# A change to a kernel

A Trainium2 kernel in raw Bass. Each change is traced through the code before it is run; then its result is given, and at the end why.

## The inputs

From the reference program:

~~~python
D_MODEL = 1024
BATCH = 1
SEQ = 256
DEPTH = 2
N_A_LAYERS = max(1, DEPTH // 2)
N_B_LAYERS = DEPTH - N_A_LAYERS
D_RNN = 1536
N_RNN_BLOCKS = 16
RNN_BLOCK = D_RNN // N_RNN_BLOCKS
CONV_WIDTH = 4
RGLRU_C = 8.0
D_FF = -(-8 * D_MODEL // (3 * 256)) * 256
N_HEADS = 16
N_KV_GROUPS = 4
HEADS_PER_GROUP = N_HEADS // N_KV_GROUPS
D_QK = 96
D_V = 64
ROPE_DIMS = D_QK // 4
ROPE_THETA = 500000.0
CMP_BLOCK = 32
CMP_STRIDE = 16
CMP_HIDDEN = 256
SEL_BLOCK = 64
SEL_TOPK = 8
WINDOW = 512
Q_BLOCK = 128
N_BRANCH = 3
EPS = 1e-6
DEPTH_2 = 1
CHUNK = 64
N_PREV_CHUNKS = 8
BAND = (N_PREV_CHUNKS + 1) * CHUNK
HEAD_DIM = 64
H_A = 8
H_B = 4
V_DIM_B = 2 * HEAD_DIM
W_A = H_A * HEAD_DIM
QK_B = H_B * 2 * HEAD_DIM
W_B = H_B * V_DIM_B
REL_CLIP = 128
N_REL = 2 * REL_CLIP + 1
ROT_DIM = HEAD_DIM // 4
D_FF_2 = 4 * D_MODEL
LN_EPS = 1e-5
RMS_EPS = 1e-5
NEG_INF = -1e30
DEEPNORM_ALPHA = (2.0 * DEPTH_2) ** 0.25
DEEPNORM_BETA = (8.0 * DEPTH_2) ** -0.25
N_GATES = 2
def setup_inputs(seed=0):
    out = dict(first_inputs(seed))
    for name, value in second_inputs(seed + 1).items():
        if name != "x":
            out[name + "_2"] = value
    return out
def setup_inputs(seed=0):
    import zlib
    import numpy as np
    out = dict(_drawn_inputs(seed))
    spreads = {}
    factors = {'norm_g': 3.971,
     'a_conv_b': 3.758,
     'a_b_ra': 8.0,
     'a_b_ix': 8.0,
     'kv_norm_g': 8.0,
     'cmp_pos_k': 8.0,
     'cmp_pos_v': 12.178,
     'b_gate_bias': 52.41,
     'b_gate_2': 6.33,
     'rel_bias_2': 2.995,
     'lambda_q1_2': 8.0,
     'lambda_k1_2': 8.0,
     'lambda_q2_2': 46.568,
     'lambda_k2_2': 36.936,
     'subln_g_2': 5.672,
     'ln1_b_2': 2.708,
     'ln2_b_2': 2.798}
    for name, (base, spread) in spreads.items():
        noise = np.random.default_rng([zlib.crc32(name.encode()), seed]).standard_normal(out[name].shape)
        drawn = base * np.exp(spread * noise) if base else spread * noise
        out[name] = __import__('jax').numpy.asarray(drawn.astype(out[name].dtype))
    for name, factor in factors.items():
        out[name] = (out[name] * factor).astype(out[name].dtype)
    return out
~~~

## The kernel

This version passes the check below. Parts that the changes do not touch are left out, as marked.

~~~python
from contextlib import ExitStack
import numpy as np
import concourse.bass as bass
from concourse import mybir
from concourse.alu_op_type import AluOpType as ALU
ACT = mybir.ActivationFunctionType
AX_X = mybir.AxisListType.X
F32 = mybir.dt.float32
F32R = mybir.dt.float32r
BF16 = mybir.dt.bfloat16
I32 = mybir.dt.int32
P = 128
S = 256
NT = S // P
D = 1024
KD = D // P
# ... lines 17 to 19 left out
RB = 96
# ... lines 21 to 26 left out
H1, G1, DQK, DV = 16, 4, 96, 64
ROT1 = 24
# ... lines 29 to 34 stand in the diff
LAM_INIT = 0.2
EPS2 = 1e-5
# ... lines 37 to 40 left out
N_RAW, N_SPLIT = 4, 3
# ... lines 42 to 65 left out
SIGNALS = (
    "rounded", "low_done", "unit_used", "gates_zeroed",
    "half_set", "consts_cast", "added", "squared", "stat_done", "rstd_done", "zn_act", "zn_dve",
    "turned", "xt_hi", "xt_lo", "q_turned", "in_hi", "in_lo", "x2_hi", "x2_lo", "acc_done", "scaled", "spread", "rep",
    "rep_read",
    "zero_pad", "xb_made", "tap0", "conv", "ch_made", "xc_ready", "gelu", "gates_done", "sig_r", "sig_i", "gated",
# ... lines 72 to 78 stand in the diff
    "bias_masked", "angle", "sined", "rope2", "lam_sums", "lam_exp", "small_done", "x2_ready", "qk_made",
    "rot2", "pair_turned", "pair_dve", "scored2", "nmax2", "probs2", "mixed2", "p2_turned", "pT2", "valued2",
# ... lines 81 to 84 left out
def build(nc, a, out):
    with ExitStack() as top:
        def sb(name, shape, dt, stack=top):
            return stack.enter_context(nc.sbuf_tensor(name, shape, dt))
        def semaphore(name):
            return top.enter_context(nc.semaphore(name))
        sig = {name: semaphore(name) for name in SIGNALS}
# ... lines 92 to 95 left out
        s_gb1 = semaphore("gate_bias_landed")
# ... lines 97 to 118 left out
        rstd = sb("rstd", [P, 8], F32)
# ... lines 120 to 125 left out
        banks = [top.enter_context(nc.psum_tensor(f"bank{i}", [P, 512], F32)) for i in range(8)]
        ph = ExitStack()
# ... lines 128 to 134 left out
        yy = xb[:, :, 0:S]
# ... lines 136 to 142 stand in the diff
        w2v = sb("w2v", [P, 2, DV], F32, ph)
        pos_k = sb("pos_k", [DQK, CB], F32, ph)
        pos_v = sb("pos_v", [P, CB // 2], F32, ph)
# ... lines 146 to 157 stand in the diff
        pT = [sb(f"pT{i}", [P, 512], F32, ph) for i in range(NB1)]
        o1 = sb("o1", [P, NT, H1 * DV], F32, ph)
        nm1 = sb("nm1", [P, NT, H1, 2], F32, ph)
        dn1 = sb("dn1", [P, NT, H1, 2], F32, ph)
        rd1 = sb("rd1", [P, NT, H1, 2], F32, ph)
        ph.close()
        ph = ExitStack()
# ... lines 165 to 178 left out
        va = sb("va", [P, NT, WA], F32, p2)
        qb = zn[:, :, 0:WA]
        kb = zn[:, :, WA:2 * WA]
        vb = sb("vb", [P, NT, WA], F32, p2)
# ... lines 183 to 201 left out
        ident = c_("ident", P)
        work_f = flat(work[:, :, :])
        units, U = [], {}
        def add_w(key, src3):
            U[key] = len(units)
            units.append(("w", src3))
        def rows(w, k0, nk, c0, nc_):
            return w[k0 * P:(k0 + nk) * P, c0:c0 + nc_].rearrange("(k p) n -> p k n", p=P)
# ... lines 210 to 232 left out
        for s_ in range(4):
            for k0 in (0, 4):
                add_w(("kv", s_, k0 // 4), rows(a["kv_w"], k0, 4, 512 * s_, min(512, KV - 512 * s_)))
# ... lines 236 to 251 stand in the diff
                add_w(("slab2", s_, k0 // 4), rows(w_in2, k0, 4, c0, 512))
        for u in range(8):
            add_w(("gates2", u), rows(w_in2, 0, KD, 6 * WA + 256 * u, 256))
        for c0 in range(2):
# ... lines 256 to 261 left out
        def gate_pieces(g, slot):
            base, first = (0, 256, 640), (0, 0, P)
            res = []
            for m, w in enumerate((a["a_w_ra"], a["a_w_ix"])):
                for b in range(GRP):
                    r0 = RB * b
                    while r0 < RB * (b + 1):
# ... lines 269 to 273 left out
                        r0 = r1
            return res
        def pair_pieces(what, slot):
            w, k0, c0, n = what
# ... lines 278 to 282 left out
        def width(u):
            kind, src = units[u]
            if kind == "gates":
                return 1792, P
            return (UNIT, P) if kind == "pair" else (src.shape[1] * src.shape[2], src.shape[0])
        raw_at, at = {}, [0] * N_RAW
        for u in range(NU):
# ... lines 290 to 298 stand in the diff
            return (sig["acc_done"], 3 * i + b + 1) if b < 3 else (sig["unit_used"], ACC_LAST[i] + 1)
        tiles = {(0, 0): 0, (0, 1): 1, (1, 0): 2, (1, 1): 3, (1, 2): 4, (2, 1): 5, (2, 2): 6}
        rnn_uses = [(kind, n, j) for kind, n in order0 for j in range(3 if kind == "g" else 1)]
        rnn_place = {use: x_ for x_, use in enumerate(rnn_uses)}
# ... lines 303 to 314 left out
        for i in range(NS1 + 4):
# ... lines 316 to 320 left out
            if i >= 4 and steps[i - 4][2] == 3:
                t, g, _ = steps[i - 4]
# ... lines 323 to 359 left out
        def sync_program(sp):
# ... lines 361 to 363 left out
            for u, (kind, src) in enumerate(units):
# ... lines 365 to 375 left out
                else:
                    p_, k_, n_ = src.shape
# ... lines 378 to 385 left out
        def gpsimd_program(pool):
# ... lines 387 to 408 left out
            pool.dma_start(gb[:, :], a["gate_bias"][0:1, :].to_broadcast([P, 3 * H1])).then_inc(s_gb1, 16)
            pool.dma_start(w2k[:, :, :], a["cmp_w2_k"].rearrange("(m p) n -> p m n", p=P)).then_inc(s_w2, 16)
            pool.dma_start(w2v[:, :, :], a["cmp_w2_v"].rearrange("(m p) n -> p m n", p=P)).then_inc(s_w2, 16)
# ... lines 412 to 423 stand in the diff
            pool.dma_start(pos_i[:, :], a["positions"]).then_inc(s_b2, 16)
            for i, nm in enumerate(("lambda_q1_2", "lambda_k1_2", "lambda_q2_2", "lambda_k2_2")):
                pool.dma_start(lamv[:, i, :], a[nm][0:1, :].to_broadcast([P, HD])).then_inc(s_b2, 16)
            pool.dma_start(subg[:, :], a["subln_g_2"][0:1, :].to_broadcast([P, 2 * HD])).then_inc(s_b2, 16)
# ... lines 428 to 440 left out
        def tensor_program(pe):
            def mm(out_, lhs, rhs, start, stop):
                return pe.matmul(out_, lhs, rhs, start=start, stop=stop, skip_group_check=True)
            def tr(out_, x, n=P):
                return pe.transpose(out_, x, ident[0:n, 0:n])
            def take(key):
                u = U[key]
                pe.wait_ge(sig["low_done"], u + 1)
                return whi[u % N_SPLIT], wlo[u % N_SPLIT]
            def three(out_, stat_, mov, cols_s, cols_m, start, stop):
                (sh, sl), (mh_, ml_) = stat_, mov
                mm(out_, cols_s(sh), cols_m(mh_), start, False)
                mm(out_, cols_s(sh), cols_m(ml_), False, False)
                return mm(out_, cols_s(sl), cols_m(mh_), False, stop)
# ... lines 455 to 612 left out
            def project_pieces(s_, key, xh, xl, w, banks_, waits, after=None, aside=None):
                for hf in range(2):
                    hi, lo = take((*key, hf))
                    for t, bk in enumerate(banks_):
                        if hf == 0:
                            for wait in waits[t]:
                                pe.wait_ge(*wait)
                        m = piece(banks[bk][:, 0:w], t, hf, hi, lo, xh, xl, w, after, aside)
                        if t == 1:
                            m.then_inc(sig["unit_used"], 1)
                        elif hf == 1:
                            m.then_inc(sig["slab_t0"], 1)
                        yield
            def slab_done(s_):
                return [(sig["slab_act"], s_ + 1)], [(sig["slab_dve"], s_ + 1)]
            def kv_slab(s_):
                waits = {0: ([], []), 1: ([], [(sig["added"], 8)]), 2: slab_done(0),
                         3: ([(sig["x2_lo"], 8)], [(sig["x2_lo"], 8)])}[s_]
                for _ in project_pieces(s_, ("kv", s_), xth, xtl, min(512, KV - 512 * s_), SLAB_BANKS[s_], waits,
                                        1 if s_ == 0 else None, opening(1, 1) if s_ == 0 else None):
                    pass
            def keys_T(off, n_out, waits, bks, twice=False):
                for g, bk in zip((0, 2), bks):
                    for wait in waits[g // 2]:
                        pe.wait_ge(*wait)
                    dh = n_out // 2 if twice else n_out
# ... lines 639 to 654 stand in the diff
            hidT = work_f[:, 2 * CH:2 * CH + 4 * G1 * NC].rearrange("p (x h c) -> p x h c", x=2, h=2)
            vcs = [kv[:, x_, 0:2 * 4 * DV].rearrange("p (g j v) -> p g j v", g=2, j=4) for x_ in range(NT)]
            pc = work_f[:, 1024:2048].rearrange("p (t h c) -> p t h c", t=NT, h=H1)
            pcT = work_f[:, 0:1024].rearrange("p (t g s) -> p t g s", t=NT, g=G1)
            def hidden(n):
# ... lines 660 to 679 left out
                m.then_inc(sig["unit_used"], 1)
            def hidden_T(x_):
                bk = 2 + x_
                pe.wait_ge(sig["hid"], x_ + 1)
                for h_ in range(2):
# ... lines 685 to 692 stand in the diff
                next(q_parts)
                next(q_parts)
            def heads_T(t, g, bank, signal):
                for j in range(4):
                    h = 4 * g + j
# ... lines 698 to 706 stand in the diff
            def scores_c(g, slots):
                for t, slot in enumerate(slots):
                    if g == 0:
                        pe.wait_ge(sig["kc"], 1)
# ... lines 711 to 733 left out
            m.then_inc(sig["kc_made"], 1)
            load_c(0, (0, 2), [(sig["keys_act"], 4), (sig["hidT"], 1)])
            q_unit()
            hidden(5)
            scores_c(0, (0, 1))
# ... lines 739 to 761 stand in the diff
                    load_c(2, (7, 0), [b7_before[("c", 2)], (sig["headsc_dve"], 2)])
# ... lines 763 to 785 left out
            def load_group(k):
                t, g, _ = steps[4 * k]
# ... lines 788 to 794 stand in the diff
                t, g, j = steps[i]
                k, nk, bk, slot = i // 4, P * (t + 1), s_bank[i % 3], (i // 4) % 4
# ... lines 797 to 800 left out
                elif i == 2:
                    pe.wait_ge(sig["slab_act"], 7)
# ... lines 803 to 811 left out
            def weights_T(i):
                t, g, j = steps[i]
                bk = t_bank[i % 2]
                if i >= 2:
                    pe.wait_ge(sig["pT_dve"] if i % 2 else sig["pT_act"], i // 2)
# ... lines 817 to 823 stand in the diff
                m.then_inc(sig["p_turned"], 1)
            def values1(i):
                t, g, j = steps[i]
                k = i // 4
                bk = k % 2
# ... lines 829 to 854 left out
            for t in range(NT):
                pe.wait_ge(sig["o_added"], max(o_at[(t, g)] for g in range(G1)))
                for k in range(KD):
# ... lines 858 to 860 left out
                    if t == NT - 1:
                        m.then_inc(sig["turned"], 1)
            for u4 in range(4):
                hi, lo = take(("w_o", u4))
                if u4 == 0:
                    pe.wait_ge(sig["xt_lo"], 2 * KD)
                accumulate(2, hi, lo, xth, xtl, 2 * u4, u4 == 0, u4 == 3,
# ... lines 868 to 878 stand in the diff
                project_T(hi, lo, QK_BANK[u4], xth, xtl).then_inc(sig["unit_used"], 1)
                if u4 == 0:
                    pe.wait_ge(sig["half_set"], 2)
                    pe.wait_ge(sig["spread"], 1)
                    mm(banks[0][:, 0:S], ones[:, :], rot_tmp[:, 0, 0:S], True, True).then_inc(sig["rep"], 1)
            def pair_T(src, pair, n):
                if n == 0:
                    pe.wait_ge(sig["qk_made"], 4)
# ... lines 887 to 889 left out
                for j in range(2):
                    for t in range(NT):
                        h = 2 * pair + j
# ... lines 893 to 904 stand in the diff
            def gates_b(c):
                u8, j = c // 2, c % 2
                hi, lo = take(("gates2", u8))
                bank = gate2_bank(c)
# ... lines 909 to 915 stand in the diff
                    pe.wait_ge(sig["gate2_read"], c - 2)
                m = project_T(hi, lo, bank, xth, xtl, chunks=(j,), offs=(0,))
                m.then_inc(sig["unit_used"] if j else sig["gate2_done"], 1)
            def scores2(i):
                kind, h, t = steps2[i]
                nk = P * (t + 1)
                if kind == "a":
                    bk = s2_banks(i)[0]
# ... lines 924 to 930 stand in the diff
                    mm(banks[bk][:, 0:nk], qaT[r0:r0 + HD, h // 2, P * t:P * (t + 1)],
                       kaT[r0:r0 + HD, h // 2, 0:nk], True, True).then_inc(sig["scored2"], 1)
# ... lines 933 to 935 left out
                for s2 in range(2):
                    r0 = HD * s2
# ... lines 938 to 955 left out
            def values2(i):
                kind, h, t = steps2[i]
                pe.wait_ge(sig["pT2"], i + 1)
# ... lines 959 to 970 stand in the diff
                m.then_inc(sig["valued2"], 1)
# ... lines 972 to 1020 left out
        def scalar_program(act):
            own = Steps(sig["act_own"])
            split_next = [0]
            def fn(out_, x, func, bias=0.0, scale=1.0, accum=None):
                return act.activation(out_, x, func, bias=bias, scale=scale, accum_out=accum)
            def split_ahead(key, beyond=2):
                while split_next[0] <= min(U[key] + beyond, NU - 1):
                    u = split_next[0]
                    split_next[0] += 1
                    n, np_ = width(u)
                    act.wait_ge(raw_landed[u % N_RAW], raw_at[u])
                    if u >= N_SPLIT:
                        act.wait_ge(sig["unit_used"], u - N_SPLIT + 1)
                    act.copy(whi[u % N_SPLIT][0:np_, 0:n], raw[u % N_RAW][0:np_, 0:n]).then_inc(sig["rounded"], 1)
# ... lines 1035 to 1235 left out
            def keys_T(n_, dst, n_out, bk):
                act.wait_ge(sig["keys_turned"], 2 * n_ + 1)
                act.copy(dst, banks[bk][0:n_out, :].rearrange("p (g s) -> p g s", g=2)).then_inc(sig["keys_act"], 1)
# ... lines 1239 to 1242 left out
            hid = work_f[0:G1 * NC, 0:2 * CH].rearrange("p (x n) -> p x n", x=2)
# ... lines 1244 to 1258 left out
            def hidden(n):
                split_ahead(("hid", n))
                if n in (3, 5):
                    x_ = n // 2 - 1
                    act.wait_ge(sig["unit_used"], U[("hid", n)] + 1)
                    act.wait_ge(sig["bv_split"], 2)
                    fn(hid[:, x_, :], banks[2 + x_][0:G1 * NC, 0:CH], ACT.Gelu_apprx_tanh).then_inc(sig["hid"], 1)
            def q_unit(c):
                s_, hf = c // 2, c % 2
                split_ahead(("q", s_, hf))
                if hf:
# ... lines 1270 to 1276 stand in the diff
                if g >= 2:
                    act.wait_ge(sig["scored_c"], 2 * g)
                act.copy(qT[slot][:, :, :],
                         banks[bank][0:DQK, :].rearrange("p (h s) -> p h s", h=4)).then_inc(sig["headsc_act"], 1)
# ... lines 1281 to 1289 left out
            q_unit(3)
            hidden(4)
            load_c(0, 2, 1)
# ... lines 1293 to 1300 stand in the diff
                if r in (0, 2):
                    load_c(2 + r // 2, 0, 3)
                elif r == 6:
                    act.wait_ge(sig["pc_shift"], 1)
                    fn(pcv, pcv, ACT.Exp).then_inc(sig["pc_exp"], 1)
# ... lines 1306 to 1368 left out
            def slab2(s_, dst, scale):
                split_ahead(("slab2", s_, 0))
                yield
                yield
                split_ahead(("slab2", s_, 1))
                act.wait_ge(sig["slab_t0"], s_ + 1)
                act.wait_ge(sig["scaled"], 2)
# ... lines 1376 to 1382 stand in the diff
                if u4 == 0:
# ... lines 1384 to 1392 stand in the diff
                    split_ahead(("gates2", u8))
                act.wait_ge(sig["gate2_read"], c + 1)
                fn(gT[:, c, :], gT[:, c, :], ACT.Sigmoid, bias=v_("bgate", c)).then_inc(sig["gate2_sig"], 1)
            def softmax2(i):
# ... lines 1397 to 1405 left out
                c0 = HA + 2 * h
# ... lines 1407 to 1456 left out
        def vector_program(dve):
# ... lines 1458 to 1461 left out
            def ts(out_, x, s1, s2, op0, op1=ALU.bypass):
                return dve.tensor_scalar(out_, x, s1, s2, op0, op1)
            def stt(out_, x, s, y, op0, op1):
                return dve.scalar_tensor_tensor(out_, x, s, y, op0, op1)
            def split_ahead(key, beyond=2):
                while split_next[0] <= min(U[key] + beyond, NU - 1):
                    u = split_next[0]
                    split_next[0] += 1
                    n, np_ = width(u)
                    r, h, l = raw[u % N_RAW][0:np_], whi[u % N_SPLIT][0:np_], wlo[u % N_SPLIT][0:np_]
                    dve.wait_ge(sig["rounded"], u + 1)
                    tt(l[:, 0:n], r[:, 0:n], h[:, 0:n].bitcast(F32), ALU.subtract).then_inc(sig["low_done"], 1)
# ... lines 1474 to 1564 left out
            dve.tensor_copy(ident_b[:, :], c_("ident", P)).then_inc(sig["consts_cast"], 1)
# ... lines 1566 to 1680 left out
            def keys_T(n_, dst, n_out, bk):
                dve.wait_ge(sig["keys_turned"], 2 * n_ + 2)
                dve.tensor_copy(dst, banks[bk][0:n_out, :].rearrange("p (g s) -> p g s",
                                                                     g=2)).then_inc(sig["keys_dve"], 1)
# ... lines 1685 to 1702 left out
            kview = lambda o: kv[:, :, o:o + G1 * DQK].rearrange("p t (g d) -> p t g d", g=G1)
            hidT = work_f[:, 2 * CH:2 * CH + 4 * G1 * NC].rearrange("p (x h c) -> p x h c", x=2, h=2)
# ... lines 1705 to 1711 stand in the diff
            sum_k = work_f[0:DQK, 0:n_k].rearrange("p (l g c) -> p g c l", g=G1, c=NC)
            kl = kcmpT.rearrange("p g (c l) -> p g c l", l=CS)
            dve.wait_ge(sig["keys_act"], 1)
            dve.wait_ge(sig["keys_dve"], 1)
# ... lines 1716 to 1727 left out
            sum_v = work_f[:, 0:n_v].rearrange("p (k g c) -> p g c k", g=G1, c=NC)
# ... lines 1729 to 1732 left out
            for odd in range(2):
                ps_ = slice(DV * odd, DV * odd + DV)
# ... lines 1735 to 1740 left out
            for i in range(2):
                dve.wait_ge(sig["bv_round"], i + 1)
                tt(flat(htl[i][:, :, :])[:, 0:half_v], work_f[:, half_v * i:half_v * (i + 1)],
                   flat(hth[i][:, :, :])[:, 0:half_v].bitcast(F32), ALU.subtract).then_inc(sig["bv_split"], 1)
            dve.wait_ge(sig["slab_act"], 2)
            dve.wait_ge(sig["slab_dve"], 2)
            rope(kview(off_ks), G1, ROT1, tc1, ts1).then_inc(sig["rope_done"], 1)
            kv_slab(3)
            dve.wait_ge(sig["slab_act"], 4)
            dve.wait_ge(sig["slab_dve"], 4)
            dve.wait_ge(sig["rope_done"], 1)
# ... lines 1752 to 1760 stand in the diff
                if hf:
# ... lines 1762 to 1768 stand in the diff
                if g >= 2:
# ... lines 1770 to 1774 left out
                dve.wait_ge(sig["rope_done"], 2)
# ... lines 1776 to 1790 left out
            dve.wait_ge(sig["kc_made"], 1)
            dve.tensor_copy(kcT[:, :], banks[1][0:DQK, 0:G1 * NC]).then_inc(sig["kc"], 1)
            load_c(0, 0, 0)
            q_unit(4)
            split_ahead(("hid", 5))
# ... lines 1796 to 1817 stand in the diff
                [P, NT, H1, NC])
            nmax, den, wgt = scl[:, 0], scl[:, 1], scl[:, 2]
            wide = lambda x: x[:, :, :, None].to_broadcast([P, NT, H1, NC])
# ... lines 1821 to 1895 left out
            def values1(i):
# ... lines 1897 to 1905 left out
                src = banks[(i // 4) % 2][:, :].rearrange("p (h b v) -> p h b v", h=4, b=2)
# ... lines 1907 to 1981 left out
            tt(rot_tmp[:, 0, 0:S].rearrange("p (t q) -> p t q", t=NT), ident[:, None, :].to_broadcast([P, NT, P]),
               rstd[:, 0:NT, None].to_broadcast([P, NT, P]), ALU.mult).then_inc(sig["spread"], 1)
            def slab2(s_, dst, scale):
                split_ahead(("slab2", s_, 0))
                yield
                yield
                split_ahead(("slab2", s_, 1))
                yield
                dve.wait_ge(sig["unit_used"], U[("slab2", s_, 1)] + 1)
# ... lines 1991 to 1997 stand in the diff
                if u4 == 0:
# ... lines 1999 to 2006 left out
                stt(dst[:, pair, :], banks[QK_BANK[u4]][:, :].rearrange("p (c s) -> p c s", c=2),
                    (RS, 1.0)[u4 // 2], rep[:, None, :].to_broadcast([P, 2, S]), ALU.mult,
                    ALU.mult).then_inc(sig["qk_made"], 1)
# ... lines 2010 to 2012 left out
                                banks[7][:, :].rearrange("p (h s) -> p h s", h=2)).then_inc(sig["pair_dve"], 1)
# ... lines 2014 to 2034 stand in the diff
            def gates_b(c):
# ... lines 2036 to 2039 left out
                else:
                    dve.wait_ge(sig["unit_used"], U[("gates2", u8)] + 1)
                tt(gT[:, c, :], banks[gate2_bank(c)][:, 0:S], rep[:, :], ALU.mult).then_inc(sig["gate2_read"], 1)
            def softmax2(i):
# ... lines 2044 to 2054 left out
                c0 = HA + 2 * h
# ... lines 2056 to 2068 left out
            def values2(i):
                kind, h, t = steps2[i]
                if kind == "a" and h == HA - 1:
                    bk = t
# ... lines 2073 to 2218 left out
~~~

## The check

Each version is built for the chip and then run in the instruction-level simulator with its race detector on. The run must end, and the outputs must be finite and agree with the reference within bounds. A version can fail by a data race, a semaphore race, a deadlock, NaN or inf, wrong values, a read of memory that it has not written, or a refusal by the build. The simulator fills memory that was never written with NaN and refuses most reads of bytes that still belong to an earlier tile. The race detector takes semaphore waits and drains, with what follows from them, as order. Queue order serves between TensorE's matmuls and transposes, except in the row-tile case below; on another engine it does not order a compute instruction's write after an earlier compute instruction's read, whatever the distance. It also counts as data races, when nothing orders them, two engines on one PSUM bank and 32-partition quadrant, reads included; two matmuls from different row tiles of one tiling mode into one bank and quadrant; and two Pool instructions in which different Q7 cores both read or both write the same 16 partitions, the cores being counted from each operand's start partition. A wait on an engine's compute instruction covers its earlier compute instructions. Most reads of SBUF or PSUM bytes last written under another tensor's name are refused, padding included.

## Change 1, to the kernel above

~~~diff
--- before.py
+++ after.py
@@ -29,6 +29,7 @@
 KV = 3 * G1 * (DQK + DV)
 CB, CS, CH = 32, 16, 256
 NC = (S - CB) // CS + 1
+QW = (H1 * DQK + 3 * H1) // 4
 HA, HB, HD = 8, 4, 64
 WA = HA * HD
 ROT2 = 16
@@ -72,7 +73,7 @@
     "lam_log", "decay", "exps", "sq_in", "sqrts", "scanned", "made", "p_round", "p_ready",
     "gate_up", "act_gate", "h_made", "h_turned", "h_round", "h_split",
     "slab_t0", "slab_act", "slab_dve", "keys_turned", "keys_act", "keys_dve", "sum_k", "bk_round", "bk_split",
-    "sum_v", "bv_round", "bv_split", "rope_done", "vc_zero", "pc_zero", "hid", "hid_turned", "hidT", "kc_made", "kc",
+    "sum_v", "bv_round", "bv_split", "rope_done", "vc_zero", "pc_zero", "v_twice", "hT_zero", "hid", "hid_turned", "hidT", "kc_made", "kc",
     "headsc_turned", "headsc_act", "headsc_dve", "q_rot", "scored_c", "g1_sum", "vc_made", "vc", "gates1",
     "heads_turned", "heads_act", "heads_dve", "scored", "nmax", "probs", "p_turned", "pT_act", "pT_dve", "valued",
     "pc_masked", "pc_shift", "pc_exp", "pc_done", "pc_turned", "pcT", "valued_c", "o_added",
@@ -136,7 +137,7 @@
         ph.close()
         ph = ExitStack()
         kv = sb("kv", [P, NT, KV], F32, ph)
-        q = sb("q", [P, NT, H1 * DQK], F32, ph)
+        q = sb("q", [P, NT, 4 * QW], F32, ph)
         gb = sb("gb", [P, 3 * H1], F32, ph)
         gt = sb("gt", [P, NT, 3 * H1], F32, ph)
         w2k = sb("w2k", [P, 2, DQK], F32, ph)
@@ -146,12 +147,16 @@
         kT = sb("kT", [DQK, G1, 2, S], F32, ph)
         kcT = sb("kcT", [DQK, G1 * NC], F32, ph)
         qT = [sb(f"qT{i}", [DQK, 4, P], F32, ph) for i in range(4)]
+        v_twice = q[:, :, :].rearrange("p t n -> p (t n)")[:, 2 * G1 * S:3 * G1 * S].rearrange("p (t n) -> p t n", t=NT)
         scl = sb("scl", [P, 8, NT, H1], F32, ph)
         q2 = ExitStack()
         x2h = sb("x2h", [P, KD, S], F32R, q2)
         x2l = sb("x2l", [P, KD, S], F32R, q2)
-        bkh = sb("bkh", [DQK, CB, G1 * NC], F32R, q2)
-        bkl = sb("bkl", [DQK, CB, G1 * NC], F32R, q2)
+        q3 = ExitStack()
+        bkh = sb("bkh", [DQK, CB, G1 * NC], F32R, q3)
+        bkl = sb("bkl", [DQK, CB, G1 * NC], F32R, q3)
+        q3.close()
+        hidT4 = sb("hidT4", [P, 2, G1, 4, 32], F32, q2)
         q2.close()
         NB1 = 4
         pb = [sb(f"pb{i}", [P, 512], F32, ph) for i in range(NB1)]
@@ -236,16 +241,16 @@
         cmp_w = [a["cmp_w1_k"][l0 * DQK:(l0 + 8) * DQK, :].rearrange("(l d) n -> d l n", d=DQK)
                  for l0 in range(0, CB, 8)]
         cmp_w += [rows(a["cmp_w1_v"], k0, 8, 0, CH) for k0 in (0, 8)]
-        for c, src in enumerate(cmp_w):
-            add_w(("hid", c), src)
-            add_w(("q", c // 2, c % 2), rows(a["b_w_q"][0], 4 * (c % 2), 4, 512 * (c // 2), 512))
-        add_w(("gates1",), rows(a["b_w_q"][0], 0, KD, H1 * DQK, 3 * H1))
+        for c in range(8):
+            if c < 6:
+                add_w(("hid", c), cmp_w[c])
+            add_w(("q", c // 2, c % 2), rows(a["b_w_q"][0], 4 * (c % 2), 4, QW * (c // 2), QW))
         for u in range(4):
             add_w(("w_o", u), rows(a["b_w_o"][0], 2 * u, 2, 0, D))
         ffn_units(1, a["ffn_w_gu"][1], a["ffn_w_down"][1], FF1, True)
         w_in2 = a["w_in_2"][0]
-        for s_, c0 in ((7, 2 * WA), (8, 3 * WA), (9, 4 * WA), (10, 5 * WA)):
-            if s_ == 8:
+        for s_, c0 in ((8, 2 * WA), (9, 3 * WA), (10, 4 * WA), (11, 5 * WA)):
+            if s_ == 9:
                 for u in range(4):
                     add_w(("qa", u), rows(w_in2, 0, KD, 256 * u, 256))
             for k0 in (0, 4):
@@ -290,9 +295,9 @@
             at[u % N_RAW] += 16 * n_pieces(u)
             raw_at[u] = at[u % N_RAW]
         BANK_ORDER = (4, 5, 6, 7, 0, 1, 2, 3)
-        SLAB_BANKS = ((4, 5), (2, 3), (4, 5), (6, 7), (4, 5), (6, 7), (4, 5))
+        SLAB_BANKS = ((4, 5), (2, 3), (4, 5), (6, 7), (4, 5), (6, 7), (4, 5), (6, 7))
         QK_BANK = (2, 3, 6, 7)
-        SLAB2_BANKS = {7: (4, 5), 8: (2, 3), 9: (2, 3), 10: (2, 3)}
+        SLAB2_BANKS = {8: (4, 5), 9: (2, 3), 10: (2, 3), 11: (2, 3)}
         ACC_LAST = [U[("rnn_out", 5)], U[("down", 0, 10)], U[("w_o", 3)], U[("down", 1, 10)], U[("mix", 3)],
                     U[("down", 2, 15)]]
         def acc_wait(i, b):
@@ -412,12 +417,20 @@
             pool.dma_start(pos_k[:, :], a["pos_k"]).then_inc(s_w2, 16)
             pool.dma_start(pos_v[:, :], a["pos_v"]).then_inc(s_w2, 16)
             root(3)
+            pool.wait_ge(sig["slab_act"], 2)
+            pool.wait_ge(sig["slab_dve"], 2)
+            for t in range(NT):
+                pool.tensor_copy(v_twice[:, t, :].rearrange("p (g r v) -> p g r v", g=G1, r=2),
+                                 kv[:, t, G1 * DQK:G1 * (DQK + DV)].rearrange("p (g v) -> p g v", g=G1)[:, :, None, :]
+                                 .to_broadcast([P, G1, 2, DV])).then_inc(sig["v_twice"], 1)
             pool.wait_ge(sig["keys_act"], 2)
             pool.wait_ge(sig["keys_dve"], 2)
             pool.memset(kv[:, :, 0:2 * 4 * DV], 0.0).then_inc(sig["vc_zero"], 1)
             pc = work_f[:, 1024:2048].rearrange("p (t h c) -> p t h c", t=NT, h=H1)
             pool.wait_ge(sig["bv_split"], 2)
             pool.memset(pc[:, :, :, NC:32], 0.0).then_inc(sig["pc_zero"], 1)
+            pool.wait_ge(sig["unit_used"], U[("hid", 3)] + 1)
+            pool.memset(hidT4[:, :, :, :, NC:32], 0.0).then_inc(sig["hT_zero"], 1)
             root(4)
             pool.wait_ge(sig["added"], 12)
             pool.dma_start(bc[:, 0, :], a["final_g"][None, :].to_broadcast([P, D])).then_inc(s_fg, 16)
@@ -639,16 +652,15 @@
                     for j in range(2):
                         for t in range(NT):
                             src = kv[:, t, off + (g + j) * dh:off + (g + j + 1) * dh]
-                            at = lambda r0: banks[bk][r0:r0 + dh, S * j + P * t:S * j + P * (t + 1)]
-                            m = tr(at(0), src)
                             if twice:
-                                m = mm(at(dh), src, ident, True, True)
+                                src = v_twice[:, t, n_out * (g + j):n_out * (g + j + 1)]
+                            m = tr(banks[bk][0:n_out, S * j + P * t:S * j + P * (t + 1)], src)
                     m.then_inc(sig["keys_turned"], 1)
             kv_slab(0)
             kv_slab(1)
             keys_T(0, DQK, [[(sig["x2_lo"], 12), (sig["slab_act"], 1), (sig["slab_dve"], 1)], [(sig["x2_lo"], 16)]], (0, 1))
             kv_slab(2)
-            keys_T(G1 * DQK, P, [[(sig["keys_act"], 1), (sig["slab_act"], 2), (sig["slab_dve"], 2)], [(sig["keys_dve"], 1)]],
+            keys_T(G1 * DQK, P, [[(sig["keys_act"], 1), (sig["v_twice"], 2)], [(sig["keys_dve"], 1)]],
                    (0, 1), twice=True)
             kv_slab(3)
             hid = work_f[0:G1 * NC, 0:2 * CH].rearrange("p (x n) -> p x n", x=2)
@@ -685,8 +697,8 @@
                     m = tr(banks[bk][:, G1 * NC * h_:G1 * NC * (h_ + 1)], hid[:, x_, P * h_:P * (h_ + 1)], n=G1 * NC)
                 m.then_inc(sig["hid_turned"], 1)
             def q_all():
-                for s_ in range(3):
-                    yield from project_pieces(4 + s_, ("q", s_), x2h, x2l, 512, SLAB_BANKS[4 + s_],
+                for s_ in range(4):
+                    yield from project_pieces(4 + s_, ("q", s_), x2h, x2l, QW, SLAB_BANKS[4 + s_],
                                               slab_done(2 + s_))
             q_parts = q_all()
             def q_unit():
@@ -698,9 +710,8 @@
                     m = tr(banks[bank][0:DQK, P * j:P * (j + 1)], q[:, t, DQK * h:DQK * (h + 1)])
                 m.then_inc(signal, 1)
             def load_c(g, bks, waits):
-                s_ = (0, 1, 2, 2)[g]
-                pe.wait_ge(sig["slab_act"], 5 + s_)
-                pe.wait_ge(sig["slab_dve"], 5 + s_)
+                pe.wait_ge(sig["slab_act"], 5 + g)
+                pe.wait_ge(sig["slab_dve"], 5 + g)
                 for t in range(NT):
                     pe.wait_ge(*waits[t])
                     heads_T(t, g, bks[t], sig["headsc_turned"])
@@ -739,23 +750,15 @@
             load_c(1, (0, 2), [(sig["headsc_dve"], 1), (sig["headsc_act"], 1)])
             q_unit()
             hidden_T(1)
-            hi, lo = take(("gates1",))
-            wg = [x[:, 0:KD * 3 * H1].rearrange("p (k n) -> p k n", n=3 * H1) for x in (hi, lo)]
-            pe.wait_ge(sig["slab_act"], 6)
-            for t in range(NT):
-                for k in range(KD):
-                    m = three(banks[6][:, 3 * H1 * t:3 * H1 * (t + 1)], (x2h, x2l), wg,
-                              lambda x: x[:, k, P * t:P * (t + 1)], lambda w: w[:, k, :], k == 0, k == KD - 1)
-            m.then_inc(sig["unit_used"], 1)
+            q_unit()
             pe.wait_ge(sig["headsc_act"], 2)
             pe.wait_ge(sig["hidT"], 2)
-            for p4 in range(4):
-                ps_ = slice(32 * p4, 32 * p4 + NC)
-                for g in range(G1):
-                    for h_ in range(2):
-                        m = mm(banks[2][ps_, DV * g:DV * (g + 1)], hidT[:, 1, h_, NC * g:NC * (g + 1)], w2v[:, h_, :],
-                               h_ == 0, h_ == 1)
-                m.then_inc(sig["vc_made"], 1)
+            for g in range(G1):
+                for h_ in range(2):
+                    m = mm(banks[2][:, DV * g:DV * (g + 1)], hidT4[:, h_, g, :, :].rearrange("p r c -> p (r c)"),
+                           w2v[:, h_, :], h_ == 0, h_ == 1)
+            m.then_inc(sig["vc_made"], 1)
+            q_unit()
             scores_c(1, (2, 3))
             def rest(r):
                 if r == 0:
@@ -788,7 +791,7 @@
                 if k:
                     pe.wait_ge(*b7_before[("group", k)])
                 else:
-                    pe.wait_ge(sig["slab_dve"], 6)
+                    pe.wait_ge(sig["slab_dve"], 8)
                 pe.wait_ge(sig["q_rot"], g + 1)
                 heads_T(t, g, q_bank, sig["heads_turned"])
             def scores(i):
@@ -817,7 +820,7 @@
                 elif i == 0:
                     pe.wait_ge(sig["slab_dve"], 7)
                 else:
-                    pe.wait_ge(sig["g1_sum"], 1)
+                    pe.wait_ge(sig["slab_act"], 8)
                 pe.wait_ge(sig["probs"], i + 1)
                 for x_ in range(2 * (t + 1)):
                     m = tr(banks[bk][:, P * x_:P * (x_ + 1)], pb[i % NB1][:, P * x_:P * (x_ + 1)])
@@ -868,11 +871,11 @@
                            (lambda: turn_quarter(2, 2, 0)) if u4 == 3 else None)
             ffn(1, FF1, 2, 2, lambda: turn_quarter(3, 3, 0))
             def slab2(s_):
-                if s_ == 7:
+                if s_ == 8:
                     return project_pieces(s_, ("slab2", s_), xth, xtl, 512, (4, 5), ([], []), 3, opening(3, 3))
-                waits = slab_done(s_ - 1) if s_ > 8 else ([(sig["qk_made"], 1)], [(sig["qk_made"], 2)])
+                waits = slab_done(s_ - 1) if s_ > 9 else ([(sig["qk_made"], 1)], [(sig["qk_made"], 2)])
                 return project_pieces(s_, ("slab2", s_), xth, xtl, 512, (2, 3), waits)
-            for _ in slab2(7):
+            for _ in slab2(8):
                 pass
             for u4 in range(4):
                 hi, lo = take(("qa", u4))
@@ -893,12 +896,12 @@
                         m = tr(banks[7][:, S * j + P * t:S * j + P * (t + 1)], src[:, t, P * h:P * (h + 1)])
                 m.then_inc(sig["pair_turned"], 1)
             def slabs_b():
-                yield from slab2(8)
-                for n_, _ in enumerate(slab2(9)):
+                yield from slab2(9)
+                for n_, _ in enumerate(slab2(10)):
                     if n_ < 2:
                         pair_T(qb, n_, n_)
                     yield
-                for n_, _ in enumerate(slab2(10)):
+                for n_, _ in enumerate(slab2(11)):
                     if n_ >= 2:
                         pair_T(kb, n_ - 2, n_)
                     yield
@@ -909,7 +912,7 @@
                 if c == 0:
                     pe.wait_ge(sig["pair_dve"], 4)
                 elif c < 3:
-                    pe.wait_ge(sig["slab_act"] if c == 1 else sig["slab_dve"], 11)
+                    pe.wait_ge(sig["slab_act"] if c == 1 else sig["slab_dve"], 12)
                 elif c in (7, 8):
                     pe.wait_ge(sig["ob_ready"], c - 6)
                 else:
@@ -924,7 +927,7 @@
                     if i == 0:
                         pe.wait_ge(sig["qk_made"], 4)
                     if i < 2:
-                        pe.wait_ge(sig["slab_dve"] if i else sig["slab_act"], 8)
+                        pe.wait_ge(sig["slab_dve"] if i else sig["slab_act"], 9)
                     else:
                         pe.wait_ge(sig["probs2"], i - 1)
                     r0 = HD * (h % 2)
@@ -959,12 +962,12 @@
                 v, w, b0 = (va, HD, 0) if kind == "a" else (vb, 2 * HD, 2)
                 bk = b0 + t
                 if i == 0:
-                    pe.wait_ge(sig["slab_act"], 8)
-                    pe.wait_ge(sig["slab_dve"], 8)
+                    pe.wait_ge(sig["slab_act"], 9)
+                    pe.wait_ge(sig["slab_dve"], 9)
                 if kind == "b" and h == 0:
                     pe.wait_ge(sig["gate2_read"], 5 + t)
-                    pe.wait_ge(sig["slab_act"], 11)
-                    pe.wait_ge(sig["slab_dve"], 11)
+                    pe.wait_ge(sig["slab_act"], 12)
+                    pe.wait_ge(sig["slab_dve"], 12)
                 for x_ in range(t + 1):
                     m = mm(banks[bk][:, w * h:w * (h + 1)], pT2[i % NB2][:, P * x_:P * (x_ + 1)],
                            v[:, x_, w * h:w * (h + 1)], x_ == 0, x_ == t)
@@ -1270,7 +1273,7 @@
                     act.wait_ge(sig["slab_t0"], 5 + s_)
                     act.wait_ge(sig["bv_split"], 2)
                     act.wait_ge(sig["scaled"], 1)
-                    fn(q[:, 0, 512 * s_:512 * s_ + 512], banks[SLAB_BANKS[4 + s_][0]][:, :], ACT.Copy,
+                    fn(q[:, 0, QW * s_:QW * (s_ + 1)], banks[SLAB_BANKS[4 + s_][0]][:, 0:QW], ACT.Copy,
                        scale=rstd[:, 2:3]).then_inc(sig["slab_act"], 1)
             def load_c(g, bank, slot):
                 act.wait_ge(sig["headsc_turned"], 2 * g + 2)
@@ -1293,8 +1296,8 @@
             q_unit(4)
             hidden(5)
             load_c(1, 2, 3)
-            q_unit(5)
-            split_ahead(("gates1",))
+            for c in (5, 6, 7):
+                q_unit(c)
             act.wait_ge(sig["g1_sum"], 1)
             fn(gt[:, :, :], gt[:, :, :], ACT.Sigmoid).then_inc(sig["gates1"], 1)
             def rest(r):
@@ -1376,7 +1379,7 @@
                 fn(dst[:, 0, :], banks[SLAB2_BANKS[s_][0]][:, :], ACT.Copy, scale=scale).then_inc(sig["slab_act"], 1)
                 yield
                 yield
-            for _ in slab2(7, va, rstd[:, 0:1]):
+            for _ in slab2(8, va, rstd[:, 0:1]):
                 pass
             for u4 in range(4):
                 split_ahead(("qa", u4))
@@ -1384,9 +1387,9 @@
                     act.wait_ge(sig["rep"], 1)
                     act.copy(rep[:, :], banks[0][:, 0:S]).then_inc(sig["rep_read"], 1)
             def slabs_b():
-                yield from slab2(8, qb, rstd[:, 2:3])
-                yield from slab2(9, kb, rstd[:, 0:1])
-                yield from slab2(10, vb, rstd[:, 0:1])
+                yield from slab2(9, qb, rstd[:, 2:3])
+                yield from slab2(10, kb, rstd[:, 0:1])
+                yield from slab2(11, vb, rstd[:, 0:1])
             def gates_b(c):
                 u8, j = c // 2, c % 2
                 if j == 0:
@@ -1705,7 +1708,7 @@
             vcs = [kv[:, x_, 0:2 * 4 * DV].rearrange("p (g j v) -> p g j v", g=2, j=4) for x_ in range(NT)]
             pc = work_f[:, 1024:2048].rearrange("p (t h c) -> p t h c", t=NT, h=H1)
             pcv = pc[:, :, :, 0:NC]
-            q4 = q[:, :, :].rearrange("p t (h d) -> p t h d", h=H1)
+            q4 = q[:, :, 0:H1 * DQK].rearrange("p t (h d) -> p t h d", h=H1)
             kv_slab(0)
             kv_slab(1)
             keys_T(0, kcmpT[:, 2:4, :], DQK, 1)
@@ -1752,9 +1755,16 @@
             rope(kview(off_kw), G1, ROT1, tc1, ts1).then_inc(sig["rope_done"], 1)
             def hidden_T(x_):
                 dve.wait_ge(sig["hid_turned"], x_ + 1)
-                dve.tensor_copy(hidT[:, x_, :, :],
-                                banks[2 + x_][:, 0:2 * G1 * NC].rearrange("p (h c) -> p h c",
-                                                                          h=2)).then_inc(sig["hidT"], 1)
+                turned = banks[2 + x_][:, 0:2 * G1 * NC]
+                if x_ == 0:
+                    m = dve.tensor_copy(hidT[:, 0, :, :], turned.rearrange("p (h c) -> p h c", h=2))
+                else:
+                    dve.wait_ge(sig["hT_zero"], 1)
+                    src = turned.rearrange("p (h g c) -> p h g c", h=2, g=G1)
+                    for h_ in range(2):
+                        m = dve.tensor_copy(hidT4[:, h_, :, :, 0:NC],
+                                            src[:, h_, :, None, :].to_broadcast([P, G1, 4, NC]))
+                m.then_inc(sig["hidT"], 1)
             def q_unit(c):
                 s_, hf = c // 2, c % 2
                 split_ahead(("q", s_, hf))
@@ -1762,7 +1772,7 @@
                     dve.wait_ge(sig["unit_used"], U[("q", s_, 1)] + 1)
                     dve.wait_ge(sig["bv_split"], 2)
                     dve.wait_ge(sig["scaled"], 1)
-                    ts(q[:, 1, 512 * s_:512 * s_ + 512], banks[SLAB_BANKS[4 + s_][1]][:, :], rstd[:, 3:4], None,
+                    ts(q[:, 1, QW * s_:QW * (s_ + 1)], banks[SLAB_BANKS[4 + s_][1]][:, 0:QW], rstd[:, 3:4], None,
                        ALU.mult).then_inc(sig["slab_dve"], 1)
             def load_c(g, bank, slot):
                 dve.wait_ge(sig["headsc_turned"], 2 * g + 1)
@@ -1796,22 +1806,21 @@
             load_c(1, 0, 2)
             q_unit(5)
             hidden_T(1)
-            split_ahead(("gates1",))
-            dve.wait_ge(sig["unit_used"], U[("gates1",)] + 1)
-            dve.wait_ge(s_gb1, 16)
-            for t in range(NT):
-                m = stt(gt[:, t, :], banks[6][:, 3 * H1 * t:3 * H1 * (t + 1)], rstd[:, t:t + 1], gb[:, :], ALU.mult,
-                        ALU.add)
-            m.then_inc(sig["g1_sum"], 1)
+            q_unit(6)
+            dve.wait_ge(sig["vc_made"], 1)
+            dve.wait_ge(sig["vc_zero"], 1)
             for p4 in range(4):
                 ps_ = slice(32 * p4, 32 * p4 + NC)
-                dve.wait_ge(sig["vc_made"], p4 + 1)
-                if p4 == 0:
-                    dve.wait_ge(sig["vc_zero"], 1)
                 for x_ in range(NT):
                     dve.tensor_copy(vcs[x_][ps_, :, p4, :],
                                     banks[2][ps_, 2 * DV * x_:2 * DV * (x_ + 1)].rearrange("p (g v) -> p g v", g=2)
                                     ).then_inc(sig["vc"], 1)
+            q_unit(7)
+            dve.wait_ge(s_gb1, 16)
+            dve.wait_ge(sig["slab_act"], 8)
+            dve.wait_ge(sig["slab_dve"], 8)
+            stt(gt[:, :, :], q[:, :, H1 * DQK:4 * QW], float(DQK ** 0.5),
+                gb[:, None, :].to_broadcast([P, NT, 3 * H1]), ALU.mult, ALU.add).then_inc(sig["g1_sum"], 1)
             gview = gt[:, :, :].rearrange("p t (h b) -> p t h b", b=3)
             sc = banks[sc_bank][:, 0:NT * H1 * NC].rearrange("p (t h c) -> p t h c", t=NT, h=H1)
             mk = lambda name: c_(name, NT * NC).rearrange("p (t c) -> p t c", t=NT)[:, :, None, :].to_broadcast(
@@ -1991,7 +2000,7 @@
                 dve.wait_ge(sig["scaled"], 2)
                 ts(dst[:, 1, :], banks[SLAB2_BANKS[s_][1]][:, :], scale, None, ALU.mult).then_inc(sig["slab_dve"], 1)
                 yield
-            for _ in slab2(7, va, rstd[:, 1:2]):
+            for _ in slab2(8, va, rstd[:, 1:2]):
                 pass
             for u4 in range(4):
                 split_ahead(("qa", u4))
@@ -2014,21 +2023,21 @@
             def rotated(s_, x):
                 dve.wait_ge(sig["slab_act"], s_ + 1)
                 dve.wait_ge(sig["slab_dve"], s_ + 1)
-                if s_ == 8:
+                if s_ == 9:
                     dve.wait_ge(sig["q_rot"], 4)
                     dve.wait_ge(sig["rope2"], 1)
                 else:
                     dve.wait_ge(sig["rot2"], 1)
                 rope(x.rearrange("p t (h d) -> p t h d", h=8), 8, ROT2, rope_c2, rope_s2).then_inc(sig["rot2"], 1)
             def slabs_b():
-                yield from slab2(8, qb, rstd[:, 3:4])
-                rotated(8, qb)
-                for n_, _ in enumerate(slab2(9, kb, rstd[:, 1:2])):
+                yield from slab2(9, qb, rstd[:, 3:4])
+                rotated(9, qb)
+                for n_, _ in enumerate(slab2(10, kb, rstd[:, 1:2])):
                     if n_ < 2:
                         pair_T(qbT, n_, n_)
                     yield
-                rotated(9, kb)
-                for n_, _ in enumerate(slab2(10, vb, rstd[:, 1:2])):
+                rotated(10, kb)
+                for n_, _ in enumerate(slab2(11, vb, rstd[:, 1:2])):
                     if n_ >= 2:
                         pair_T(kbT, n_ - 2, n_)
                     yield
~~~

### Trace

1. Hunks in order.
 - `QW = (1536+48)/4 = 396`.
 - New semaphores `v_twice` and `hT_zero`.
 - `q` becomes [P, 2, 1584]. View `v_twice` covers flat 2048:3072 of `q`. `bkh`/`bkl` move to a nested stack, and `hidT4` is placed where they were.
 - Units: q has 8 units of 4 x 396, `gates1` is gone, second-layer slabs are renumbered 8..11.
 - `SLAB_BANKS` gains (6, 7); `SLAB2_BANKS` keys shift.
 - Pool: two copies into `v_twice`, a memset of the `hidT4` padding.
 - PE: `keys_T` twice reads `v_twice`; `q_all` has four slabs; `load_c` waits 5+g; the gates block is replaced by q units; the vc matmuls use 128 columns; waits are changed in `load_group`, `weights_T`, `slab2`, `gates_b`, `scores2`, `values2`.
 - ACT: q writes are 396 wide, units 6 and 7 added, slabs renumbered.
 - DVE: `q4` slice, `hidden_T` into `hidT4`, q writes, one `vc_made` wait, `g1_sum` from `q`, slabs renumbered.

2. `v_twice` range. `q` holds 3168 words per partition, so 2048:3072 fits, and n = 512 = 4*2*64. Pool reads `kv[:, t, 384:640]`, columns that slabs 0 and 1 write (0:512, 512:1024). It waits for `slab_act` 2 and `slab_dve` 2, so both rows exist. Each copy has three free dims on both sides and starts at partition 0, so the same cores serve the same partitions. SBUF to SBUF is legal for Pool.

3. Can a q slab overwrite `v_twice` too early? Row 1 starts at flat 1584. Slab 0 of row 1 ends at 1980, slab 1 covers 1980:2376 and touches the view. DVE writes it after `unit_used` of ("q",1,1), a PE instruction later than the `keys_T` transposes, and PE waited `v_twice` 2 before these. Both the WAR and the WAW against Pool close. Row 0 ends at 1584, outside the view. The definition of the other views over `q` (`kcmpT` and the like) is left out; the offset `2 * G1 * S` leaves two such blocks below it.

4. Pool later clears `kv[:, :, 0:512]`, which its own copy read. Queue order does not order a write after a read there. The memset waits `keys_act` 2, which follows `keys_turned` 3, which follows PE's wait on `v_twice` 2. Ordered, with no cycle, since PE needs only Pool's copies at that point. Does the DVE rope of `off_ks` touch 384:640? The offset's definition is left out; the printed k/v layout of the first branch takes 0:640.

5. `keys_T` twice: n_out = 128, `src = v_twice[:, t, 128(g+j):128(g+j+1)]`, output `banks[bk][0:128, ...]`. Rows are (r, v), two copies of v, as the old pair at 0 and 64 gave. When not twice, dh = 96 and the output is rows 0:96. The dropped slab waits follow from `v_twice` 2.

6. `hidT4` has 1024 words, 4096 bytes, over `bkh` (32*60*4 = 7680 bytes). `bkl` is not reached. `bkh` serves the k units hid 0..3. Pool waits `unit_used` of hid 3, so the reads are over. The padding 15:32 is set by Pool, 0:15 by DVE for both h_; together every word is written under `hidT4`. DVE waits `hT_zero` 1, and PE waits `hidT` 2, which covers both. The DVE copies have three free dims. The memset has four (2,4,4,17): the Trainium skill describes operands by a 4-D tensor layout with the partitions apart, so it fits; the three outer ones also collapse into 32 steps of 32.

7. vc matmul: stationary `hidT4[:, h_, g]` flattened is 128 contiguous columns, moving `w2v[:, h_, :]` is 64, output `banks[2][:, 64g:64g+64]`. Group g starts at h_=0 and ends at h_=1 before the next group opens. By the Trainium skill's PSUM page a start clears only bits, so finished groups keep their data. Partition 32*p4+c holds block c, which is where DVE reads. Bank 2 is free after `headsc_act` 2. Only one `vc_made` increment and one printed wait for it remain.

8. Later aliases: `pb` and `pT` take 16384 bytes over `x2h`/`x2l`, and `o1` lies over `hidT4`. Units q6 and q7 read `x2h`/`x2l`. `pb` holds results of scores PE issues after q7. `o1` holds attention outputs, after DVE's own `vc_made` wait. No reader is left behind on the printed lines.

9. q units: 4*396 = 1584 words, less than a 512-wide unit of 2048. A bank takes 396 words. `q_all` yields 16 times. Calls were six and are now eight, two `next` each, so no exhaustion. Columns end at 1584, the weight's width (the old gates began at 1536, 48 wide).

10. Banks of slab 7: (6,7), last used by slab 5; the wait is `slab_done(5)`, counts 6. Slab 6 waits `slab_done(4)`. After it, `load_group(0)` waits `slab_dve` 8 for bank 7, and `weights_T(1)` waits `slab_act` 8 for bank 6, where `g1_sum` guarded the old gates. `b7_before` is left out, but `load_group(0)` takes its wait straight from the slab, so it is the first use.

11. `load_c(g)`: group g spans 384g to 384g+384, and 384(g+1) <= 396(g+1), so slabs 0..g suffice. For g=1 (384:768) slab 1 is needed, count 6. For g=3 count 8.

12. Deadlock test. PE: q5, hidden_T(1), q6, vc, q7. With three split slots, unit u needs u-3 used. ACT in q5 splits up to q31, which needs hid 5, already used. In q6 it splits w_o 0, which needs q21; PE does q5 before. In q7 it splits w_o 1, which needs q30 used, and PE's q6 needs nothing of ACT beyond earlier steps. DVE: `hidden_T(1)`, q6, then `vc_made`: PE gets there after `hidT` 2 and q6. DVE q7 then waits for PE q7, which needs `slab_act`/`slab_dve` 6 only. `g1_sum` waits `slab_act` 8, which ACT gives before it waits `g1_sum`. Pool's wait for hid 3 stands before `root(4)`, a later norm. No cycle.

13. Gate values: q columns are scaled by `rstd[:, 2:3]` and `rstd[:, 3:4]`; the sum multiplies by `DQK ** 0.5`. This restores the value if columns 2:4 are rstd times DQK^-0.5; the line that makes them is left out, but they scale the queries. `q4` stops at 1536, so the rope spares the gate columns. DVE waits both slab counts, its own included, and `s_gb1`.

14. Second layer: slab 8 gives counts 9; `values2` waits 9, then 12; `gates_b` 12; `rotated` s_+1 with its first branch at 9; `slab2` waits `slab_done(s_-1)` for 10 and 11. On ACT `slab_t0` reaches s_+1 = 9 after eight earlier slabs. Consistent. `q` grows by 384 bytes, which shifts later tensors slightly; the total cannot be formed.

15. Weighing: no fault is found. The riskiest new access is Pool's memset of `hidT4` over `bkh`, closed by `pool.wait_ge(sig["unit_used"], U[("hid", 3)] + 1)`; next is `v_twice` inside `q`, closed by the q unit's `unit_used` wait. What remains is in unprinted lines: aliases over `q`, the rope's waits, space. A pass is the forecast.

Verdict before the run: it passes the check (chance of passing: 82 in 100).

### Result

The version passed the check. It also gave the right result on a Trainium2 chip.

## Why change 1 passed

A near version failed with a data race:

~~~text
PsumBankConflict: PSUM bank conflict (core 0): Activation READ(bank4) and the earlier PE WRITE(bank4) both use PSUM bank 4, partitions 0-31, and nothing orders them: the earlier instruction is PE instruction #3730 and engine Activation is only synchronized with PE instructions through #3718.
Prior Instruction I-8517 :  PE Matmult wait:S[in_lo]>=60 out=[dt.float32@bank4_set:[[512, 128], [1, 512]]] in=[dt.float32r@whi1_set+1536:[[2048, 128], [1, 512]], dt.float32r@xtl_set+1792:[[2048, 128], [1, 128]]] start_tensor_calc=False stop_tensor_calc=True tile_size=(128, 128) tile_position=(0, 0)  update:S[slab_t0]++1
[cut]
~~~

From that version to this one (the hunks that bear on the fault; 6 others are left out):

~~~diff
--- before.py
+++ after.py
@@ -250,6 +250,6 @@
         ffn_units(1, a["ffn_w_gu"][1], a["ffn_w_down"][1], FF1, True)
         w_in2 = a["w_in_2"][0]
-        for s_, c0 in ((7, 2 * WA), (8, 3 * WA), (9, 4 * WA), (10, 5 * WA)):
-            if s_ == 8:
+        for s_, c0 in ((8, 2 * WA), (9, 3 * WA), (10, 4 * WA), (11, 5 * WA)):
+            if s_ == 9:
                 for u in range(4):
                     add_w(("qa", u), rows(w_in2, 0, KD, 256 * u, 256))
@@ -298,5 +298,5 @@
         SLAB_BANKS = ((4, 5), (2, 3), (4, 5), (6, 7), (4, 5), (6, 7), (4, 5), (6, 7))
         QK_BANK = (2, 3, 6, 7)
-        SLAB2_BANKS = {7: (4, 5), 8: (2, 3), 9: (2, 3), 10: (2, 3)}
+        SLAB2_BANKS = {8: (4, 5), 9: (2, 3), 10: (2, 3), 11: (2, 3)}
         ACC_LAST = [U[("rnn_out", 5)], U[("down", 0, 10)], U[("w_o", 3)], U[("down", 1, 10)], U[("mix", 3)],
                     U[("down", 2, 15)]]
@@ -872,9 +872,9 @@
             ffn(1, FF1, 2, 2, lambda: turn_quarter(3, 3, 0))
             def slab2(s_):
-                if s_ == 7:
+                if s_ == 8:
                     return project_pieces(s_, ("slab2", s_), xth, xtl, 512, (4, 5), ([], []), 3, opening(3, 3))
-                waits = slab_done(s_ - 1) if s_ > 8 else ([(sig["qk_made"], 1)], [(sig["qk_made"], 2)])
+                waits = slab_done(s_ - 1) if s_ > 9 else ([(sig["qk_made"], 1)], [(sig["qk_made"], 2)])
                 return project_pieces(s_, ("slab2", s_), xth, xtl, 512, (2, 3), waits)
-            for _ in slab2(7):
+            for _ in slab2(8):
                 pass
             for u4 in range(4):
@@ -963,10 +963,10 @@
                 bk = b0 + t
                 if i == 0:
-                    pe.wait_ge(sig["slab_act"], 8)
-                    pe.wait_ge(sig["slab_dve"], 8)
+                    pe.wait_ge(sig["slab_act"], 9)
+                    pe.wait_ge(sig["slab_dve"], 9)
                 if kind == "b" and h == 0:
                     pe.wait_ge(sig["gate2_read"], 5 + t)
-                    pe.wait_ge(sig["slab_act"], 11)
-                    pe.wait_ge(sig["slab_dve"], 11)
+                    pe.wait_ge(sig["slab_act"], 12)
+                    pe.wait_ge(sig["slab_dve"], 12)
                 for x_ in range(t + 1):
                     m = mm(banks[bk][:, w * h:w * (h + 1)], pT2[i % NB2][:, P * x_:P * (x_ + 1)],
@@ -1380,5 +1380,5 @@
                 yield
                 yield
-            for _ in slab2(7, va, rstd[:, 0:1]):
+            for _ in slab2(8, va, rstd[:, 0:1]):
                 pass
             for u4 in range(4):
@@ -2001,5 +2001,5 @@
                 ts(dst[:, 1, :], banks[SLAB2_BANKS[s_][1]][:, :], scale, None, ALU.mult).then_inc(sig["slab_dve"], 1)
                 yield
-            for _ in slab2(7, va, rstd[:, 1:2]):
+            for _ in slab2(8, va, rstd[:, 1:2]):
                 pass
             for u4 in range(4):
~~~

The easiest break is the shared slab numbering. Four kv slabs and now four q slabs bring `slab_t0` to 8 before layer two. ACT's `slab2` reads its bank after `act.wait_ge(sig["slab_t0"], s_ + 1)`. Numbering the first layer-two slab 8 (`for _ in slab2(8, va, rstd[:, 0:1])`) makes that wait 9, which only the new slab's own t = 0 matmul can give.

The near version kept number 7. Its wait of 8 was already met by the last q slab, so ACT's copy of bank 4 into `va` was unordered with PE. The message shows this: Activation reads bank 4, and the PE Matmult, with `xtl` as an operand and `update:S[slab_t0]++1`, is #3730, while Activation is synchronized only through #3718. With three q slabs, as before the change, the count before layer two was 7 and number 7 was right. DVE's half waits on `unit_used` by unit index, so it did not depend on the slab number.

The rule comes from the message and from the Trainium skill's PSUM page: two engines on one bank and quadrant need an order. The later waits (9 and 12 in `values2`, `slab_done(s_ - 1)`, `rotated`) rest on the same slab numbering, counted by `slab_act` and `slab_dve`; their failures in the near version are not run.

The trace in hindsight. The forecast was right. Step 14 decided it: `slab_t0` "reaches s_+1 = 9 after eight earlier slabs". Step 12 is false where it says DVE q7 waits for PE q7, "which needs `slab_act`/`slab_dve` 6 only": those waits stand under `hf == 0`, so they belong to q6; q7 takes unit ("q", 3, 1) and waits on its `low_done`, which DVE gave in its q5 call. No cycle follows. Step 10's claim that `load_group(0)` is bank 7's first use after slab 7 was a guess, since `load_c(2, (7, 0), ...)` and `b7_before` are partly left out. Steps 3, 4, 13 and 14 (space) also leaned on left-out lines; the pass settles them for the simulator, and the chip gave the right result.

To carry over. When a change adds a step to a sequence whose index doubles as a semaphore threshold, recount the increments made before every later user and check that each wait can be met only by its own producer, in waits whose text did not change as well.
